# A change to a kernel

A Trainium2 kernel in Tile for eight cores. Each change is traced through the code before it is run; then its result is given, and at the end why.

## The inputs

From the reference program:

~~~python
D_MODEL = 4096
BATCH = 1
SEQ = 256
DEPTH = 1
POOL_WINDOWS = (2, 4, 8, 16)
POOL_GROUPS = 4
POOL_WIDTH = D_MODEL // 2
POOL_GROUP_DIM = POOL_WIDTH // POOL_GROUPS
HEAD_DIM = 128
N_Q_HEADS = D_MODEL // 256
N_KV_HEADS = N_Q_HEADS // 4
GQA_GROUP = N_Q_HEADS // N_KV_HEADS
NSA_WIDTH = N_Q_HEADS * HEAD_DIM
KV_WIDTH = N_KV_HEADS * HEAD_DIM
N_NSA_BRANCHES = 3
CMP_BLOCK = 32
CMP_STRIDE = 16
SLC_BLOCK = 64
SLC_TOPK = 16
WINDOW = 512
Q_BLOCK = 128
N_MERGE = 2
IN_WIDTHS = (POOL_WIDTH, POOL_WIDTH, NSA_WIDTH, NSA_WIDTH, KV_WIDTH, KV_WIDTH, KV_WIDTH, KV_WIDTH, KV_WIDTH, KV_WIDTH, N_NSA_BRANCHES * N_Q_HEADS, N_MERGE * D_MODEL)
IN_WIDTH = 2 * POOL_WIDTH + 2 * NSA_WIDTH + 6 * KV_WIDTH + N_NSA_BRANCHES * N_Q_HEADS + N_MERGE * D_MODEL
EPS = 1e-6
NEG_INF = -1e30
FORCED_SCORE = 1e6
kernel_name = 'hybrid_pool_nsa_gated_trunk'
_drawn_inputs = setup_float32
def setup_float32(seed: int = 0) -> dict:
    key = jax.random.key(0)
    ks = jax.random.split(key, 16)
    def nrm(k, shape, s):
        return jax.random.normal(k, shape, jnp.float32) * s
    return {
        'x': nrm(ks[0], (BATCH, SEQ, D_MODEL), 1.0),
        'norm_g': 1.0 + nrm(ks[1], (DEPTH, D_MODEL), 0.02),
        'w_in': nrm(ks[2], (DEPTH, D_MODEL, IN_WIDTH), D_MODEL ** -0.5),
        'merge_bias': nrm(ks[3], (DEPTH, N_MERGE, D_MODEL), 0.01),
        'pool_w': nrm(ks[4], (DEPTH, POOL_GROUPS, POOL_GROUP_DIM, POOL_GROUP_DIM), POOL_GROUP_DIM ** -0.5),
        'pool_scale': 1.0 + nrm(ks[5], (DEPTH, POOL_WIDTH), 0.1),
        'q_norm_g': 1.0 + nrm(ks[6], (DEPTH, HEAD_DIM), 0.02),
        'k_norm_g': 1.0 + nrm(ks[7], (DEPTH, N_NSA_BRANCHES, HEAD_DIM), 0.02),
        'cmp_pe': nrm(ks[8], (DEPTH, 2, CMP_BLOCK, HEAD_DIM), 0.1),
        'cmp_w1': nrm(ks[9], (DEPTH, 2, CMP_BLOCK * HEAD_DIM, HEAD_DIM), (CMP_BLOCK * HEAD_DIM) ** -0.5),
        'cmp_b1': nrm(ks[10], (DEPTH, 2, HEAD_DIM), 0.01),
        'cmp_w2': nrm(ks[11], (DEPTH, 2, HEAD_DIM, HEAD_DIM), HEAD_DIM ** -0.5),
        'w_pool_up': nrm(ks[12], (DEPTH, POOL_WIDTH, D_MODEL), POOL_WIDTH ** -0.5),
        'w_nsa_up': nrm(ks[13], (DEPTH, NSA_WIDTH, D_MODEL), NSA_WIDTH ** -0.5),
        'w_out': nrm(ks[14], (DEPTH, D_MODEL, D_MODEL), D_MODEL ** -0.5),
    }
def setup_float32(seed=0):
    import zlib
    import numpy as np
    out = dict(_drawn_inputs(seed))
    spreads = {}
    factors = {'norm_g': 6.14,
     'merge_bias': 36.201,
     'q_norm_g': 8.0,
     'k_norm_g': 8.0,
     'cmp_pe': 6.917,
     'cmp_b1': 27.772}
    for name, (base, spread) in spreads.items():
        noise = np.random.default_rng([zlib.crc32(name.encode()), seed]).standard_normal(out[name].shape)
        drawn = base * np.exp(spread * noise) if base else spread * noise
        out[name] = jnp.asarray(drawn.astype(out[name].dtype))
    for name, factor in factors.items():
        out[name] = (out[name] * factor).astype(out[name].dtype)
    return out
def setup_inputs():
    return {k: jnp.asarray(v).astype(jnp.bfloat16) for k, v in setup_float32(0).items()}
~~~

## The kernel

This version passes the check below.

~~~python
from contextlib import ExitStack
import ml_dtypes
import numpy as np
from concourse import bass, mybir
F32 = mybir.dt.float32
F16 = mybir.dt.float16
ENG = mybir.EngineType
BF = mybir.dt.bfloat16
ALU = mybir.AluOpType
ACTF = mybir.ActivationFunctionType
AX = mybir.AxisListType
EPS = 1e-6
NEG = -1e30
T = 256
KT = 32
C_PU, C_PZ, C_Q, C_NZ, C_KV, C_G, C_M = 0, 2048, 4096, 6144, 8192, 11264, 11312
FA, FP = 3, 5
POOLF0 = 4 * FA * 128
def input_shard_spec():
    return {}
def const_tables():
    p = np.arange(128)[:, None]
    f = np.zeros((4, 128, 4 + 2 + 512 + 32 + 128 + 5), np.float32)
    for h in range(4):
        for j in range(4):
            f[h, :, j] = 2.0 ** (-8.0 * (4 * h + j + 1) / 16)
    f[:, :, 4] = (np.arange(128) >= 31)[None]
    f[:, :, 5] = 1.0
    for t in range(2):
        tok = t * 128 + p
        key = np.arange(256)[None]
        f[:, :, 6 + t * 256:6 + (t + 1) * 256] = np.where(key <= tok, key - tok, NEG)
        end = np.arange(15)[None] * 16 + 31
        f[:, :, 518 + t * 16:518 + t * 16 + 15] = np.where(end <= tok, end - tok, NEG)
    f[:, :, 550:678] = np.eye(128)
    for h in range(4):
        for i in range(5):
            f[h, :, 678 + i] = 1.0 if (h * 5 + i) // 4 in (1, 3) else 0.0
    ident = np.eye(128).astype(ml_dtypes.bfloat16)
    a = np.zeros((4, 128, 2, 256), np.float64)
    for g, w in enumerate((2, 4, 8, 16)):
        for t in range(256):
            lo = max(t + 1 - w, 0)
            for s in range(lo, t + 1):
                a[g, s % 128, s // 128, t] += 1.0 / (t + 1 - lo)
            a[g, t % 128, t // 128, t] -= 1.0
    return f, ident, a.reshape(4, 128, 512).astype(ml_dtypes.bfloat16)
def kernel(tc, ins, outs):
    nc = tc.nc
    x = ins["x"][0]
    w_in = ins["w_in"][0]
    w_pu = ins["w_pool_up"][0]
    w_nu = ins["w_nsa_up"][0]
    w_o = ins["w_out"][0]
    out = outs[0][0]
    cf, cid, ca = const_tables()
    cf_d = nc.inline_tensor(cf, name="cf")
    cid_d = nc.inline_tensor(cid, name="cid")
    ca_d = nc.inline_tensor(ca, name="ca")
    with ExitStack() as es:
        P = es.enter_context(tc.sbuf_pool(name="main", bufs=1))
        xgT = P.tile([128, KT, T], BF, name="xgT")
        every = P.tile([128, 8, 4, T], BF, name="every")
        mine = P.tile([128, 4, T], BF, name="mine")
        yk = P.tile([128, 2 * 8 * FP * 128], BF, name="yk")
        yall = [yk[:, i * 5120:(i + 1) * 5120].rearrange("p (s a f) -> p s a f", s=8, a=FP) for i in range(2)]
        kvall = yk[:].bitcast(F16).rearrange("p (s u f) -> p s u f", s=8, u=5)
        kvunit = yk[:].bitcast(F16).rearrange("p (u f) -> p u f", u=40)
        ymine = [P.tile([128, FP, 128], BF, name=f"ymine{i}") for i in range(2)]
        osz = [(0, 0, 512), (1, 0, 256), (1, 256, 256)]
        xo = P.tile([128, 8192], BF, name="xo")
        xall = xo[:].rearrange("p (c t f) -> p c t f", c=8, t=2)
        oall = [xo[:, o * 8:(o + n) * 8].rearrange("p (r f) -> p r f", r=8) for o, n in ((0, 512), (512, 256), (768, 256))]
        omine = [P.tile([128, n], BF, name=f"omine{i}") for i, (_, _, n) in enumerate(osz)]
        kcall = P.tile([128, 8, 16], F16, name="kcall")
        kcmine = P.tile([128, 16], F16, name="kcmine")
        xres = P.tile([128, 2, 512], BF, name="xres")
        gvec = P.tile([32, 128], BF, name="gvec")
        gT = P.tile([128, 32], F32, name="gT")
        vecs = P.tile([128, 128], BF, name="vecs")
        vT = P.tile([128, 128], F32, name="vT")
        ident = P.tile([128, 128], BF, name="ident")
        identf = P.tile([128, 128], F32, name="identf")
        ss = P.tile([128, 2, 8], F32, name="ss")
        rstd = P.tile([128, 2], F32, name="rstd")
        rstd_bc = P.tile([128, T], F32, name="rstd_bc")
        mh = P.tile([128, 2, FP], F32, name="mh")
        th = P.tile([128, 2, FP, T], BF, name="th")
        pg = P.tile([128, FP, 128], F32, name="pg")
        mhalf = P.tile([128, 16], F32, name="mhalf")
        nc.vector.memset(mhalf[:], -0.5)
        nc.vector.memset(kcmine[:], 0.0)
        warm = P.tile([128, 512], BF, name="warm")
        nc.vector.memset(warm[:], 0.0)
        xc = [xall[:, c] for c in range(8)]
        def xload(c):
            nc.sync.dma_start(out=xc[c], in_=x[:, c * 512:(c + 1) * 512].rearrange("(t p) c -> p t c", p=128))
        nc.scalar.dma_start(out=gvec[:], in_=ins["norm_g"][0, :].rearrange("(k p) -> k p", p=128))
        nc.scalar.dma_start(out=ident[:], in_=cid_d[:, :])
        xload(0)
        xload(1)
        with tc.psum_pool(name="warmp", bufs=1) as WP:
            wps = WP.tile([128, 512], F32, name="wps")
            for i in range(9):
                nc.tensor.matmul(wps[:], lhsT=warm[:, 0:128], rhs=warm[:], start=True, stop=True)
        pid = nc.partition_id()
        h = pid // 2
        with tc.collective(replica_groups=[list(range(8))], sems=10,
                           shared_outs=[every[:], kcall[:], yk[:], xo[:]]) as cc:
            s_kc, s_gp, s_kv = cc.sems[0:3]
            s_y = cc.sems[3:5]
            s_o = cc.sems[5:8]
            s_gn = cc.sems[8:10]
            def program(attn):
                nf = FA if attn else FP
                f0 = h * (FA * 128) if attn else h * (FP * 128) + POOLF0
                with ExitStack() as st:
                    S = st.enter_context(tc.sbuf_pool(name="arm", bufs=1))
                    W = st.enter_context(tc.sbuf_pool(name="w", bufs=8))
                    TMP = st.enter_context(tc.sbuf_pool(name="tmp", bufs=2))
                    nmm = 4 if attn else 6
                    MM = st.enter_context(tc.psum_pool(name="mm", bufs=nmm))
                    MS = st.enter_context(tc.psum_pool(name="ms", bufs=8 - nmm))
                    st.enter_context(tc.manual_schedule(engines={ENG.PE, ENG.Activation, ENG.DVE, ENG.SP, ENG.Pool}))
                    def bank():
                        return MM.tile([128, 512], F32, name="mm", tag="mm")
                    def misc(dt=F32):
                        return MS.tile([128, 512 if dt == F32 else 1024], dt, name="ms", tag="ms")
                    def wtile():
                        return W.tile([128, 4096], BF, name="wt", tag="wt")
                    def chunks(n, ncol):
                        m = 4096 // ncol
                        return [(k, min(m, n - k)) for k in range(0, n, m)]
                    def rows(src, r0, nk, c0, ncol):
                        return src[r0:r0 + nk * 128, bass.ds(c0, ncol)].rearrange("(k p) c -> p k c", p=128)
                    def wload(src, r0, c0, ncol, nk):
                        v = wtile()[:, :nk * ncol].rearrange("p (k c) -> p k c", k=nk)
                        nc.sync.dma_start(out=v, in_=rows(src, r0, nk, c0, ncol))
                        return v
                    def fill(gen, n):
                        for _ in range(n):
                            if next(gen, None) is None:
                                return
                    def drain(gen):
                        for _ in gen:
                            pass
                    mb = ins["merge_bias"][0]
                    loads = [(1, ins["q_norm_g"][:, :]), (3, ins["k_norm_g"][0]), (2, ins["cmp_b1"][0])]
                    V_QG, V_KG, V_B1, V_PE, V_SC, V_MB = 0, 1, 4, 6, 38, 42
                    ci = 1 if attn else 0
                    loads += [(32, ins["cmp_pe"][0, ci])]
                    loads += [(4, ins["pool_scale"][0, bass.ds(h * 512, 512)].rearrange("(k p) -> k p", p=128))]
                    for m in range(2):
                        loads += [(nf, mb[m, bass.ds(f0, nf * 128)].rearrange("(k p) -> k p", p=128))]
                    r = 0
                    for n, src in loads:
                        nc.gpsimd.dma_start(out=vecs[r:r + n, :], in_=src)
                        r += n
                    nv = r
                    nc.gpsimd.dma_start(out=identf[:], in_=cf_d[0, :, 550:678])
                    if attn:
                        cst = S.tile([128, 683], F32, name="cst")
                        nc.gpsimd.dma_start(out=cst[:], in_=cf_d[bass.ds(h, 1), :, :].rearrange("o p c -> p (o c)"))
                    else:
                        am = S.tile([128, 2, 256], BF, name="am")
                        nc.gpsimd.dma_start(out=am[:].rearrange("p a b -> p (a b)"), in_=ca_d[bass.ds(h, 1), :, :].rearrange("o p c -> p (o c)"))
                    wc = []
                    c_first = (C_Q if attn else C_PU)
                    for c in range(8):
                        if c > 1:
                            xload(c)
                        if c % 2 == 0:
                            wc.append(wtile()[:].rearrange("p (k c) -> p k c", k=8))
                        nc.sync.dma_start(out=wc[-1][:, (c % 2) * 4:(c % 2) * 4 + 4, :], in_=rows(w_in, c * 512, 4, h * 512 + c_first, 512))
                    psv = misc(BF)
                    nc.tensor.transpose(psv[:, 0:32], gvec[:], ident[0:32, 0:32])
                    nc.vector.tensor_copy(gT[:], psv[:, 0:32])
                    def xtrans(c):
                        ps = misc(BF)
                        for k in range(4):
                            for t in range(2):
                                nc.tensor.transpose(ps[:, k * 256 + t * 128:k * 256 + t * 128 + 128], xc[c][:, t, k * 128:(k + 1) * 128], ident[:])
                        for k in range(4):
                            kt = c * 4 + k
                            if k % 2 == 0:
                                nc.vector.tensor_scalar(out=xgT[:, kt, :], in0=ps[:, k * 256:(k + 1) * 256], scalar1=gT[:, kt:kt + 1], scalar2=None, op0=ALU.mult)
                            else:
                                nc.scalar.activation(xgT[:, kt, :], ps[:, k * 256:(k + 1) * 256], ACTF.Copy, scale=gT[:, kt:kt + 1])
                    def xsq(c):
                        junk = TMP.tile([128, 512], BF, name="junk", tag="junk")
                        nc.scalar.activation(junk[:], xc[c][:, 0, :], ACTF.Square, accum_out=ss[:, 0, c:c + 1])
                        junk2 = TMP.tile([128, 512], BF, name="junk2", tag="junk2")
                        nc.vector.tensor_tensor_reduce(out=junk2[:], in0=xc[c][:, 1, :], in1=xc[c][:, 1, :], scale=1.0, scalar=0.0, op0=ALU.mult, op1=ALU.add, accum_out=ss[:, 1, c:c + 1])
                    def mm_t(acc, wk, kt, nb):
                        for i in range(nb):
                            nc.tensor.matmul(acc[i // 2][:, (i % 2) * 256:(i % 2) * 256 + 256], lhsT=wk[:, i * 128:(i + 1) * 128], rhs=xgT[:, kt, :],
                                             start=(kt == 0 and i % 2 == 0), stop=(kt == 31), skip_group_check=True)
                    def mm_tok(acc, wk, kt, ncol):
                        for t in range(2):
                            nc.tensor.matmul(acc[t][:, 0:ncol], lhsT=xgT[:, kt, t * 128:(t + 1) * 128], rhs=wk[:, 0:ncol], start=(kt == 0), stop=(kt == 31))
                    def half_of(acc, i):
                        return acc[i // 2][:, (i % 2) * 256:(i % 2) * 256 + 256]
                    acc = [misc(), misc()] if attn else [bank(), bank()]
                    xtrans(0)
                    xsq(0)
                    for c in range(8):
                        if c < 7:
                            xtrans(c + 1)
                            xsq(c + 1)
                        if c == 2:
                            psv = misc(BF)
                            nc.tensor.transpose(psv[:, :nv], vecs[:nv, :], ident[:nv, :nv])
                            nc.vector.tensor_copy(vT[:, :nv], psv[:, :nv])
                            nc.vector.tensor_scalar(out=mh[:, :, :nf], in0=vT[:, V_MB:V_MB + 2 * nf].rearrange("p (m f) -> p m f", m=2), scalar1=0.5, scalar2=None, op0=ALU.mult)
                        for k in range(4):
                            kt = c * 4 + k
                            (mm_t if attn else mm_tok)(acc, wc[c // 2][:, kt % 8, :], kt, 4 if attn else 512)
                    def group_t(src, src_c, ncol, post, parts=None):
                        nb = ncol // 128
                        acc = [bank() for _ in range((nb + 1) // 2)]
                        for k0, nk in chunks(32, ncol):
                            if parts is None:
                                wv = wload(src, k0 * 128, src_c, ncol, nk)
                            else:
                                wv = wtile()[:, :nk * ncol].rearrange("p (k c) -> p k c", k=nk)
                                for i, c0 in enumerate(parts):
                                    nc.sync.dma_start(out=wv[:, :, i * 128:(i + 1) * 128], in_=rows(src, k0 * 128, nk, c0, 128))
                            for k in range(nk):
                                mm_t(acc, wv[:, k, :], k0 + k, nb)
                                yield 1
                        for i in range(nb):
                            post(i, half_of(acc, i))
                    sz = S.tile([128, 4, T], F32, name="sz")
                    def post_z(i, ps):
                        zs = TMP.tile([128, T], F32, name="zs", tag="zs")
                        nc.vector.tensor_tensor(zs[:], ps, rstd_bc[:], op=ALU.mult)
                        tz = TMP.tile([128, T], F32, name="tz", tag="tz")
                        nc.scalar.activation(tz[:], zs[:], ACTF.Tanh, scale=0.5)
                        nc.vector.scalar_tensor_tensor(out=sz[:, i, :], in0=tz[:], scalar=1.0, in1=zs[:], op0=ALU.add, op1=ALU.mult)
                    def rstd_calc(zg):
                        s2 = S.tile([128, 2], F32, name="s2")
                        nc.vector.tensor_reduce(out=s2[:], in_=ss[:], axis=AX.X, op=ALU.add)
                        nc.vector.tensor_scalar(out=s2[:], in0=s2[:], scalar1=1.0 / 4096, scalar2=EPS, op0=ALU.mult, op1=ALU.add)
                        nc.gpsimd.tensor_tensor(rstd[:], s2[:], mhalf[:, 0:2], op=ALU.pow)
                        rb = S.tile([128, 2, 128], F32, name="rb")
                        for t in range(2):
                            nc.vector.tensor_copy(rb[:, t, :], rstd[:, t:t + 1].broadcast_to([128, 128]))
                        fill(zg, 12)
                        psr = misc()
                        for t in range(2):
                            nc.tensor.matmul(psr[:, t * 128:(t + 1) * 128], lhsT=rb[:, t, :], rhs=identf[:], start=True, stop=True)
                        nc.vector.tensor_copy(rstd_bc[:], psr[:, 0:256])
                    def mgroups():
                        for m in range(2):
                            def post_m(i, ps, m=m):
                                ms = TMP.tile([128, T], F32, name="ms_", tag="zs")
                                nc.vector.tensor_tensor(ms[:], ps, rstd_bc[:], op=ALU.mult)
                                nc.scalar.activation(th[:, m, i, :], ms[:], ACTF.Tanh, scale=0.5, bias=mh[:, m, i:i + 1])
                            yield from group_t(w_in, C_M + m * 4096 + f0, nf * 128, post_m)
                    def hidden(ckv):
                        Mt = S.tile([128, 32, 16], BF, name="Mt")
                        cv = ckv[:].rearrange("p (n l) -> p l n", l=16)
                        for hf in range(2):
                            nc.vector.tensor_tensor(Mt[:, hf * 16:(hf + 1) * 16, 0:15], cv[:, :, hf:hf + 15],
                                                    vT[:, V_PE + hf * 16:V_PE + hf * 16 + 16].rearrange("p (l o) -> p l o", o=1).broadcast_to([128, 16, 15]), op=ALU.add)
                        return Mt
                    def hidden_mm(Mt, w1):
                        psh = misc()
                        for l in range(32):
                            nc.tensor.matmul(psh[:, 0:15], lhsT=w1[:, l, :], rhs=Mt[:, l, 0:15], start=(l == 0), stop=(l == 31))
                        hs = S.tile([128, 16], F32, name="hs")
                        nc.vector.tensor_scalar(out=hs[:, 0:15], in0=psh[:, 0:15], scalar1=vT[:, V_B1 + ci:V_B1 + ci + 1], scalar2=None, op0=ALU.add)
                        ht = S.tile([128, 16], F32, name="ht")
                        nc.scalar.activation(ht[:, 0:15], hs[:, 0:15], ACTF.Tanh, scale=0.5)
                        nc.vector.tensor_scalar(out=ht[:, 0:15], in0=ht[:, 0:15], scalar1=0.5, scalar2=0.5, op0=ALU.mult, op1=ALU.add)
                        hid = S.tile([128, 16], BF, name="hid")
                        nc.vector.tensor_tensor(hid[:, 0:15], ht[:, 0:15], hs[:, 0:15], op=ALU.mult)
                        return hid
                    def w12():
                        w1 = wtile()[:].rearrange("p (l c) -> p l c", l=32)
                        nc.sync.dma_start(out=w1, in_=ins["cmp_w1"][0, ci].rearrange("(l p) c -> p l c", p=128))
                        w2 = S.tile([128, 128], BF, name="w2")
                        nc.sync.dma_start(out=w2[:], in_=ins["cmp_w2"][0, ci])
                        return w1, w2
                    kg = S.tile([128, 3], F32, name="kg")
                    if attn:
                        qh = S.tile([128, 4, T], BF, name="qh")
                        ql = S.tile([128, 4, T], BF, name="ql")
                        sq = S.tile([128, 4, T], BF, name="sq")
                        akv = [[bank(), bank()], [misc(), misc()]]
                        gt = S.tile([128, 2, 4, 3], F32, name="gt")
                        kvmine = S.tile([128, 5, 2, 128], F16, name="kvmine")
                        def kvgroup():
                            for k0, nk in chunks(32, 652):
                                wv = wtile()[:, :nk * 652].rearrange("p (k c) -> p k c", k=nk)
                                nc.sync.dma_start(out=wv[:, :, 0:640], in_=rows(w_in, k0 * 128, nk, h * 640 + C_KV + 512, 640))
                                nc.sync.dma_start(out=wv[:, :, 640:652], in_=rows(w_in, k0 * 128, nk, h * 12 + C_G, 12))
                                for k in range(nk):
                                    kt = k0 + k
                                    for t in range(2):
                                        for i, (c0, n) in enumerate(((0, 384), (384, 268))):
                                            nc.tensor.matmul(akv[i][t][:, 0:n], lhsT=xgT[:, kt, t * 128:(t + 1) * 128], rhs=wv[:, k, c0:c0 + n], start=(kt == 0), stop=(kt == 31))
                                    yield 1
                        def kvp(u, t):
                            return akv[0][t][:, u * 128:(u + 1) * 128] if u < 3 else akv[1][t][:, (u - 3) * 128:(u - 2) * 128]
                        for j in range(4):
                            a = half_of(acc, j)
                            nc.scalar.activation(sq[:, j, :], a, ACTF.Square)
                            nc.vector.tensor_copy(qh[:, j, :], a)
                            nc.vector.tensor_tensor(ql[:, j, :], a, qh[:, j, :], op=ALU.subtract)
                        kvg = kvgroup()
                        rstd_calc(kvg)
                        nc.vector.tensor_scalar(out=kg[:], in0=vT[:, V_KG:V_KG + 3], scalar1=vT[:, V_QG:V_QG + 1], scalar2=None, op0=ALU.mult)
                        r2 = S.tile([128, 2], F32, name="r2")
                        nc.vector.tensor_tensor(r2[:], rstd[:], rstd[:], op=ALU.mult)
                        rh = S.tile([128, 2], F32, name="rh")
                        nc.vector.tensor_scalar(out=rh[:], in0=rstd[:], scalar1=0.5, scalar2=None, op0=ALU.mult)
                        ones = S.tile([128, 1], BF, name="ones")
                        nc.vector.memset(ones[:], 1.0)
                        psn = misc()
                        for i in range(4):
                            for t in range(2):
                                nc.tensor.matmul(psn[:, i * 2 + t:i * 2 + t + 1], lhsT=sq[:, i, t * 128:(t + 1) * 128], rhs=ones[:], start=True, stop=True)
                        cn = S.tile([128, 4, 2], F32, name="cn")
                        cq = S.tile([128, 4, 2], F32, name="cq")
                        def rms_coef(dst, ssq, tmp, n, mul):
                            nc.vector.tensor_tensor(tmp, ssq, r2[:].rearrange("p (o b) -> p o b", o=1).broadcast_to([128, n, 2]), op=ALU.mult)
                            nc.vector.tensor_scalar(out=tmp, in0=tmp, scalar1=1.0 / 128, scalar2=EPS, op0=ALU.mult, op1=ALU.add)
                            nc.gpsimd.tensor_tensor(dst, tmp, mhalf[:, 0:n * 2].rearrange("p (a b) -> p a b", b=2), op=ALU.pow)
                        rms_coef(cq[:], psn[:, 0:8].rearrange("p (a b) -> p a b", b=2), cn[:], 4, None)
                        nc.vector.tensor_tensor(cq[:], cq[:], rstd[:].rearrange("p (o b) -> p o b", o=1).broadcast_to([128, 4, 2]), op=ALU.mult)
                        nc.vector.tensor_scalar(out=cq[:], in0=cq[:], scalar1=128.0 ** -0.5, scalar2=None, op0=ALU.mult)
                        bias = S.tile([128, 4, 512], F32, name="bias")
                        bc = S.tile([128, 4, 32], F32, name="bc")
                        for j in range(4):
                            nc.gpsimd.tensor_scalar(out=bc[:, j, :], in0=cst[:, 518:550], scalar1=cst[:, j:j + 1], scalar2=None, op0=ALU.mult)
                            nc.gpsimd.tensor_scalar(out=bias[:, j, :], in0=cst[:, 6:518], scalar1=cst[:, j:j + 1], scalar2=None, op0=ALU.mult)
                        drain(kvg)
                        ksq = S.tile([128, 5, 2], F32, name="ksq")
                        for u in range(5):
                            junk = TMP.tile([128, 512], BF, name="junk", tag="junk")
                            nc.scalar.activation(junk[:, 0:128], kvp(u, 0), ACTF.Square, accum_out=ksq[:, u, 0:1])
                            kcp = TMP.tile([128, T], F32, name="kcp", tag="zs")
                            nc.vector.tensor_copy(kcp[:, 0:128], kvp(u, 1))
                            junk2 = TMP.tile([128, 512], BF, name="junk2", tag="junk2")
                            nc.vector.tensor_tensor_reduce(out=junk2[:, 0:128], in0=kcp[:, 0:128], in1=kcp[:, 0:128], scale=1.0, scalar=0.0, op0=ALU.mult, op1=ALU.add, accum_out=ksq[:, u, 1:2])
                        for t in range(2):
                            nc.scalar.activation(gt[:, t, :, :].rearrange("p a b -> p (a b)"), akv[1][t][:, 256:268], ACTF.Tanh, scale=rh[:, t:t + 1])
                        nc.vector.tensor_scalar(out=gt[:], in0=gt[:], scalar1=0.5, scalar2=0.5, op0=ALU.mult, op1=ALU.add)
                        kn = S.tile([128, 5, 2], F32, name="kn")
                        ck = S.tile([128, 5, 2], F32, name="ck")
                        rms_coef(ck[:], ksq[:], kn[:], 5, None)
                        nc.vector.tensor_scalar(out=ck[:], in0=ck[:], scalar1=-1.0, scalar2=None, op0=ALU.add)
                        nc.vector.tensor_tensor(ck[:], ck[:], cst[:, 678:683].rearrange("p (a o) -> p a o", o=1).broadcast_to([128, 5, 2]), op=ALU.mult)
                        for t in range(2):
                            nc.vector.tensor_scalar(out=ck[:, :, t], in0=ck[:, :, t], scalar1=1.0, scalar2=rstd[:, t:t + 1], op0=ALU.add, op1=ALU.mult)
                        for u in range(5):
                            nc.scalar.activation(kvmine[:, u, 0, :], kvp(u, 0), ACTF.Copy, scale=ck[:, u, 0:1])
                            nc.vector.tensor_scalar(out=kvmine[:, u, 1, :], in0=kvp(u, 1), scalar1=ck[:, u, 1:2], scalar2=None, op0=ALU.mult)
                        cc.remote_dma_broadcast_einops(kvall, kvmine[:].rearrange("p u t f -> p u (t f)"), remote_sem=s_kv, repeat="R p u f -> S p R u f")
                        drain(group_t(w_in, h * 512 + C_NZ, 512, post_z))
                        w1, w2 = w12()
                        mg = mgroups()
                        fill(mg, 4)
                        cc.wait_inc(s_kv, 8, acquire=[kvall])
                        cc.wait_inc(s_kc, 8, acquire=[kcall[:]])
                        kcT = S.tile([128, 1, 16], F16, name="kcT")
                        nc.vector.tensor_copy(kcT[:], kcall[:, bass.ds(h * 2 + 1, 1), :])
                        kv = S.tile([128, 5, T], F16, name="kv")
                        for p, e in ((1, 0), (3, 1), (0, 0), (2, 1), (4, 0)):
                            g = h + 4 * p
                            src = kvunit[:, bass.ds(g + (g // 5) * 5, 1), :].rearrange("p o f -> p (o f)")
                            if e == 0:
                                nc.vector.tensor_copy(kv[:, p, :], src)
                            else:
                                nc.scalar.copy(kv[:, p, :], src)
                        identh = S.tile([128, 128], F16, name="identh")
                        nc.vector.tensor_copy(identh[:], ident[:])
                        def qk(ps, j, t, rhs):
                            nc.tensor.matmul(ps, lhsT=qh[:, j, t * 128:(t + 1) * 128], rhs=rhs, start=True, stop=False)
                            nc.tensor.matmul(ps, lhsT=ql[:, j, t * 128:(t + 1) * 128], rhs=rhs, start=False, stop=True)
                        psS = misc()
                        for j in range(4):
                            for t in range(2):
                                o = (j * 2 + t) * 16
                                qk(psS[:, o:o + 15], j, t, kcT[:, 0, 0:15])
                        pkt = misc(F16)
                        for i, p in enumerate((1, 3, 0)):
                            for t in range(2):
                                nc.tensor.transpose(pkt[:, i * 256 + t * 128:i * 256 + t * 128 + 128], kv[:, p, t * 128:(t + 1) * 128], identh[:])
                        kT = S.tile([128, 2, T], F16, name="kT")
                        for i in range(2):
                            nc.vector.tensor_scalar(out=kT[:, i, :], in0=pkt[:, i * 256:(i + 1) * 256], scalar1=kg[:, 1 + i:2 + i], scalar2=None, op0=ALU.mult)
                        cvv = S.tile([128, T], BF, name="cvv")
                        nc.scalar.copy(cvv[:], pkt[:, 512:768])
                        sc = S.tile([128, 4, 2, 16], F32, name="sc")
                        for j in range(4):
                            for t in range(2):
                                o = (j * 2 + t) * 16
                                nc.vector.scalar_tensor_tensor(out=sc[:, j, t, 0:15], in0=psS[:, o:o + 15], scalar=cq[:, j, t:t + 1], in1=bc[:, j, t * 16:t * 16 + 15], op0=ALU.mult, op1=ALU.add)
                        scv = sc[:].rearrange("p j t n -> p (j t) n")[:, :, 0:15]
                        mc = S.tile([128, 8], F32, name="mc")
                        nc.vector.tensor_reduce(out=mc[:], in_=scv, axis=AX.X, op=ALU.max)
                        nc.vector.tensor_tensor(scv, scv, mc[:].rearrange("p (a o) -> p a o", o=1).broadcast_to([128, 8, 15]), op=ALU.subtract)
                        nc.scalar.activation(scv, scv, ACTF.Exp)
                        fill(mg, 6)
                        sbs = {}
                        def stA(j):
                            for t in range(2):
                                K = 128 * (t + 1)
                                ps = misc()
                                v = ps[:, 0:2 * K].rearrange("p (b k) -> p b k", b=2)
                                for b in range(2):
                                    qk(v[:, b, :], j, t, kT[:, b, 0:K])
                                sbs[j, t] = v
                        def stB1(j):
                            for t in range(2):
                                K = 128 * (t + 1)
                                sb = TMP.tile([128, 2, K], F32, name="sb", tag=f"sb{t}")
                                nc.vector.scalar_tensor_tensor(out=sb[:], in0=sbs[j, t], scalar=cq[:, j, t:t + 1],
                                                               in1=bias[:, j:j + 1, t * 256:t * 256 + K].broadcast_to([128, 2, K]), op0=ALU.mult, op1=ALU.add)
                                nm = TMP.tile([128, 2], F32, name="nm", tag=f"nm{t}")
                                nc.vector.tensor_reduce(out=nm[:], in_=sb[:], axis=AX.X, op=ALU.max, negate=True)
                                sums = TMP.tile([128, 2], F32, name="sums", tag=f"sums{t}")
                                for b in range(2):
                                    nc.scalar.activation(sb[:, b, :], sb[:, b, :], ACTF.Exp, bias=nm[:, b:b + 1], accum_out=sums[:, b:b + 1])
                                sbs[j, t] = (sb, sums)
                        def stB2(j):
                            for t in range(2):
                                K = 128 * (t + 1)
                                sb, sums = sbs[j, t]
                                nc.vector.reciprocal(sums[:], sums[:])
                                nc.vector.tensor_tensor(sums[:], sums[:], gt[:, t, j, 1:3], op=ALU.mult)
                                pb = TMP.tile([128, 2, K], BF, name="pb", tag=f"pb{t}")
                                for b in range(2):
                                    nc.vector.tensor_scalar(out=pb[:, b, :], in0=sb[:, b, :], scalar1=sums[:, b:b + 1], scalar2=None, op0=ALU.mult)
                                sbs[j, t] = pb
                        def stC(j):
                            pt = misc(BF)
                            for t in range(2):
                                pb = sbs[j, t]
                                for b in range(2):
                                    for kb_ in range(t + 1):
                                        o = b * 384 + (t * 128 if kb_ == 0 else 256)
                                        nc.tensor.transpose(pt[:, o:o + 128], pb[:, b, kb_ * 128:(kb_ + 1) * 128], ident[:])
                                nc.tensor.transpose(pt[0:15, 768 + t * 128:768 + (t + 1) * 128], pcb[:, j * 2 + t, 0:15], ident[:])
                            ptb = TMP.tile([128, 1024], BF, name="ptb", tag="ptb")
                            nc.scalar.copy(ptb[:, 0:768], pt[:, 0:768])
                            nc.scalar.copy(ptb[0:15, 768:1024], pt[0:15, 768:1024])
                            sbs[j] = ptb
                        def stD(j):
                            ptb = sbs[j]
                            po = misc()
                            nc.tensor.matmul(po[:, 0:256], lhsT=vc[0:15, :], rhs=ptb[0:15, 768:1024], start=True, stop=False)
                            for b in range(2):
                                nc.tensor.matmul(po[:, 0:256], lhsT=kv[:, 2 + 2 * b, 0:128], rhs=ptb[:, b * 384:b * 384 + 256], start=False, stop=False)
                                nc.tensor.matmul(po[:, 128:256], lhsT=kv[:, 2 + 2 * b, 128:256], rhs=ptb[:, b * 384 + 256:b * 384 + 384], start=False, stop=(b == 1))
                            nc.vector.scalar_tensor_tensor(out=mine[:, j, :], in0=po[:, 0:256], scalar=0.5, in1=sz[:, j, :], op0=ALU.mult, op1=ALU.mult)
                        stA(0)
                        stB1(0)
                        Mt = hidden(cvv)
                        fill(mg, 4)
                        sm = S.tile([128, 8], F32, name="sm")
                        nc.vector.tensor_reduce(out=sm[:], in_=scv, axis=AX.X, op=ALU.add)
                        nc.vector.reciprocal(sm[:], sm[:])
                        smv = sm[:].rearrange("p (j t) -> p j t", t=2)
                        for t in range(2):
                            nc.vector.scalar_tensor_tensor(out=smv[:, :, t], in0=smv[:, :, t], scalar=cst[:, 4 + t:5 + t], in1=gt[:, t, :, 0], op0=ALU.mult, op1=ALU.mult)
                        pcb = S.tile([128, 8, 16], BF, name="pcb")
                        nc.vector.tensor_tensor(pcb[:, :, 0:15], scv, sm[:].rearrange("p (a o) -> p a o", o=1).broadcast_to([128, 8, 15]), op=ALU.mult)
                        stB2(0)
                        stA(1)
                        stB1(1)
                        hid = hidden_mm(Mt, w1)
                        fill(mg, 4)
                        psc = misc()
                        nc.tensor.matmul(psc[0:15, 0:128], lhsT=hid[:, 0:15], rhs=w2[:], start=True, stop=True)
                        vc = S.tile([16, 128], BF, name="vc")
                        nc.vector.tensor_copy(vc[0:15, :], psc[0:15, 0:128])
                        for j in range(4):
                            stC(j)
                            if j < 3:
                                stB2(j + 1)
                            if j < 2:
                                stA(j + 2)
                                stB1(j + 2)
                            fill(mg, 5)
                            stD(j)
                            if j % 2 == 1:
                                cc.remote_dma_broadcast_einops(every[:, :, j - 1:j + 1, :], mine[:, j - 1:j + 1, :], remote_sem=s_gn[j // 2], repeat="R p a f -> S p R a f")
                        drain(mg)
                    else:
                        u = S.tile([128, 2, 512], BF, name="u")
                        zg = group_t(w_in, h * 512 + C_PZ, 512, post_z)
                        rstd_calc(zg)
                        nc.vector.tensor_scalar(out=kg[:], in0=vT[:, V_KG:V_KG + 3], scalar1=vT[:, V_QG:V_QG + 1], scalar2=None, op0=ALU.mult)
                        sch = S.tile([128, 4], F32, name="sch")
                        nc.vector.tensor_scalar(out=sch[:], in0=vT[:, V_SC:V_SC + 4], scalar1=0.5, scalar2=None, op0=ALU.mult)
                        for t in range(2):
                            nc.scalar.activation(u[:, t, :], acc[t][:], ACTF.Copy, scale=rstd[:, t:t + 1])
                        drain(zg)
                        ckk = S.tile([128, T], BF, name="ckk")
                        def post_k(i, ps):
                            nc.vector.tensor_tensor(ckk[:], ps, rstd_bc[:], op=ALU.mult)
                        kgp = group_t(w_in, None, 128, post_k, parts=(h * 128 + C_KV,))
                        w1, w2 = w12()
                        pw = S.tile([128, 4, 512], BF, name="pw")
                        nc.sync.dma_start(out=pw[:], in_=ins["pool_w"][0, bass.ds(h, 1), :, :].rearrange("o (k p) c -> p (o k) c", p=128))
                        mT = S.tile([128, 4, T], BF, name="mT")
                        for fb in range(4):
                            ps = misc()
                            nc.tensor.matmul(ps[:, 0:256], lhsT=u[:, 0, fb * 128:(fb + 1) * 128], rhs=am[:, 0, :], start=True, stop=False)
                            nc.tensor.matmul(ps[:, 128:256], lhsT=u[:, 1, fb * 128:(fb + 1) * 128], rhs=am[:, 1, 128:256], start=False, stop=True)
                            nc.vector.tensor_copy(mT[:, fb, :], ps[:, 0:256])
                            fill(kgp, 8)
                        drain(kgp)
                        Mt = hidden(ckk)
                        for ob in range(4):
                            ps = misc()
                            for k in range(4):
                                nc.tensor.matmul(ps[:, 0:256], lhsT=pw[:, k, ob * 128:(ob + 1) * 128], rhs=mT[:, k, :], start=(k == 0), stop=(k == 3))
                            nc.vector.scalar_tensor_tensor(out=mine[:, ob, :], in0=ps[:, 0:256], scalar=sch[:, ob:ob + 1], in1=sz[:, ob, :], op0=ALU.mult, op1=ALU.mult)
                        cc.wait_inc(s_kv, 8, acquire=[kvall])
                        seen = S.tile([128, 4], F16, name="seen")
                        nc.gpsimd.tensor_copy(seen[:], kvall[:, 0::2, 0, 0])
                        cc.remote_dma_broadcast_einops(every[:], mine[:], remote_sem=s_gp, repeat="R p a f -> S p R a f")
                        hid = hidden_mm(Mt, w1)
                        mg = mgroups()
                        fill(mg, 4)
                        psc = misc()
                        nc.tensor.matmul(psc[0:15, 0:128], lhsT=hid[:, 0:15], rhs=w2[:], start=True, stop=True)
                        kcf = S.tile([16, 128], F32, name="kcf")
                        ks2 = S.tile([16, 2], F32, name="ks2")
                        nc.scalar.activation(kcf[0:15, :], psc[0:15, 0:128], ACTF.Square, accum_out=ks2[0:15, 0:1])
                        nc.vector.tensor_scalar(out=ks2[0:15, 0:1], in0=ks2[0:15, 0:1], scalar1=1.0 / 128, scalar2=EPS, op0=ALU.mult, op1=ALU.add)
                        nc.gpsimd.tensor_tensor(ks2[0:15, 1:2], ks2[0:15, 0:1], mhalf[0:15, 0:1], op=ALU.pow)
                        kcb = S.tile([16, 128], F32, name="kcb")
                        nc.vector.tensor_scalar(out=kcb[0:15, :], in0=psc[0:15, 0:128], scalar1=ks2[0:15, 1:2], scalar2=None, op0=ALU.mult)
                        fill(mg, 4)
                        pst = misc()
                        nc.tensor.transpose(pst[:, 0:15], kcb[0:15, :], identf[0:15, 0:15])
                        nc.vector.tensor_scalar(out=kcmine[:, 0:15], in0=pst[:, 0:15], scalar1=kg[:, 0:1], scalar2=None, op0=ALU.mult)
                        cc.remote_dma_broadcast_einops(kcall[:], kcmine[:], remote_sem=s_kc, repeat="R p f -> S p R f")
                        cc.wait_inc(s_kc, 8, acquire=[kcall[:]])
                        drain(mg)
                    upw = []
                    for src in (w_pu, w_nu):
                        for k0, nk in chunks(16, nf * 128):
                            v = wload(src, k0 * 128, f0, nf * 128, nk)
                            upw += [v[:, k, :] for k in range(nk)]
                    wout = [wload(w_o, kc * 1024, pid * 512, 512, 8) for kc in range(4)]
                    nc.sync.dma_start(out=xres[:], in_=x[:, bass.ds(pid * 512, 512)].rearrange("(t p) c -> p t c", p=128))
                    cc.wait_inc(s_gp, 8, acquire=[every[:, 1::2]])
                    for i in range(2):
                        cc.wait_inc(s_gn[i], 8, acquire=[every[:, 0::2, 2 * i:2 * i + 2]])
                    for half in range(2):
                        hs_ = slice(half * 128, half * 128 + 128)
                        bk = [bank() for _ in range(nf)]
                        for b in range(nf):
                            for kt in range(16):
                                nc.tensor.matmul(bk[b][:, 0:128], lhsT=upw[kt][:, b * 128:(b + 1) * 128], rhs=every[:, 2 * (kt // 4) + 1, kt % 4, hs_], start=(kt == 0), stop=(kt == 15))
                            nc.vector.scalar_tensor_tensor(out=pg[:, b, :], in0=th[:, 0, b, hs_], scalar=1.0, in1=bk[b][:, 0:128], op0=ALU.add, op1=ALU.mult)
                        for b in range(nf):
                            for kt in range(16):
                                nc.tensor.matmul(bk[b][:, 128:256], lhsT=upw[16 + kt][:, b * 128:(b + 1) * 128], rhs=every[:, 2 * (kt // 4), kt % 4, hs_], start=(kt == 0), stop=(kt == 15))
                            yt = TMP.tile([128, 128], F32, name="yt", tag="yt")
                            nc.vector.scalar_tensor_tensor(out=yt[:], in0=th[:, 1, b, hs_], scalar=1.0, in1=bk[b][:, 128:256], op0=ALU.add, op1=ALU.mult)
                            nc.vector.tensor_tensor(ymine[half][:, b, :], yt[:], pg[:, b, :], op=ALU.add)
                        cc.remote_dma_broadcast_einops(yall[half][:, :, 0:nf, :], ymine[half][:, 0:nf, :], remote_sem=s_y[half], repeat="R p a f -> S p R a f")
                        cc.wait_inc(s_y[half], 16, acquire=[yall[half]])
                    for oi, (half, c0, ncol) in enumerate(osz):
                        ps = bank()
                        for kt in range(32):
                            if kt < 4 * FA:
                                slot, b = 2 * (kt // FA), kt % FA
                            else:
                                slot, b = 2 * ((kt - 4 * FA) // FP) + 1, (kt - 4 * FA) % FP
                            nc.tensor.matmul(ps[:, 0:ncol], lhsT=yall[half][:, slot, b, :], rhs=wout[kt // 8][:, kt % 8, c0:c0 + ncol], start=(kt == 0), stop=(kt == 31))
                        nc.vector.scalar_tensor_tensor(out=omine[oi][:], in0=ps[:, 0:ncol], scalar=0.5, in1=xres[:, half, c0:c0 + ncol], op0=ALU.mult, op1=ALU.add)
                        cc.remote_dma_broadcast_einops(oall[oi], omine[oi][:], remote_sem=s_o[oi], repeat="R p f -> S p R f")
                        cc.wait_inc(s_o[oi], 16, acquire=[oall[oi]])
            with tc.If(pid % 2 == 0) as cmp:
                program(True)
            with cmp.Else():
                program(False)
        for oi, (half, c0, ncol) in enumerate(osz):
            nc.sync.dma_start(out=out[half * 128:half * 128 + 128, :].rearrange("p (r f) -> p r f", r=8)[:, :, c0:c0 + ncol], in_=oall[oi])
~~~

## The check

Each version is built for the chip and then run in the instruction-level simulator with its race detector on. The run must end, and the outputs must be finite and agree with the reference within bounds. A version can fail by a data race, a semaphore race, a deadlock, NaN or inf, wrong values, a read of memory that it has not written, or a refusal by the build. The simulator fills memory that was never written with NaN and refuses most reads of bytes that still belong to an earlier tile. Tile gives a tile its slot at its first write; tiles of one tag take their slots in the order in which the code first writes them, while other ready work may be reordered; a deadlock over slots is found when the kernel is built. The race detector takes semaphore waits and drains, with what follows from them, as order. Queue order serves between TensorE's matmuls and transposes, except in the row-tile case below; on another engine it does not order a compute instruction's write after an earlier compute instruction's read, whatever the distance. It also counts as data races, when nothing orders them, two engines on one PSUM bank and 32-partition quadrant, reads included; two matmuls from different row tiles of one tiling mode into one bank and quadrant; and two Pool instructions in which different Q7 cores both read or both write the same 16 partitions, the cores being counted from each operand's start partition. A wait on an engine's compute instruction covers its earlier compute instructions. Most reads of SBUF or PSUM bytes last written under another tensor's name are refused, padding included.

## Change 1, to the kernel above

~~~diff
--- before.py
+++ after.py
@@ -207,7 +207,7 @@
                         if c < 7:
                             xtrans(c + 1)
                             xsq(c + 1)
-                        if c == 2:
+                        if c == 6:
                             psv = misc(BF)
                             nc.tensor.transpose(psv[:, :nv], vecs[:nv, :], ident[:nv, :nv])
                             nc.vector.tensor_copy(vT[:, :nv], psv[:, :nv])
@@ -333,8 +333,8 @@
                         bias = S.tile([128, 4, 512], F32, name="bias")
                         bc = S.tile([128, 4, 32], F32, name="bc")
                         for j in range(4):
-                            nc.gpsimd.tensor_scalar(out=bc[:, j, :], in0=cst[:, 518:550], scalar1=cst[:, j:j + 1], scalar2=None, op0=ALU.mult)
-                            nc.gpsimd.tensor_scalar(out=bias[:, j, :], in0=cst[:, 6:518], scalar1=cst[:, j:j + 1], scalar2=None, op0=ALU.mult)
+                            nc.vector.tensor_scalar(out=bc[:, j, :], in0=cst[:, 518:550], scalar1=cst[:, j:j + 1], scalar2=None, op0=ALU.mult)
+                            nc.vector.tensor_scalar(out=bias[:, j, :], in0=cst[:, 6:518], scalar1=cst[:, j:j + 1], scalar2=None, op0=ALU.mult)
                         drain(kvg)
                         ksq = S.tile([128, 5, 2], F32, name="ksq")
                         for u in range(5):
@@ -502,31 +502,13 @@
                         ckk = S.tile([128, T], BF, name="ckk")
                         def post_k(i, ps):
                             nc.vector.tensor_tensor(ckk[:], ps, rstd_bc[:], op=ALU.mult)
-                        kgp = group_t(w_in, None, 128, post_k, parts=(h * 128 + C_KV,))
+                        drain(group_t(w_in, None, 128, post_k, parts=(h * 128 + C_KV,)))
                         w1, w2 = w12()
-                        pw = S.tile([128, 4, 512], BF, name="pw")
-                        nc.sync.dma_start(out=pw[:], in_=ins["pool_w"][0, bass.ds(h, 1), :, :].rearrange("o (k p) c -> p (o k) c", p=128))
-                        mT = S.tile([128, 4, T], BF, name="mT")
-                        for fb in range(4):
-                            ps = misc()
-                            nc.tensor.matmul(ps[:, 0:256], lhsT=u[:, 0, fb * 128:(fb + 1) * 128], rhs=am[:, 0, :], start=True, stop=False)
-                            nc.tensor.matmul(ps[:, 128:256], lhsT=u[:, 1, fb * 128:(fb + 1) * 128], rhs=am[:, 1, 128:256], start=False, stop=True)
-                            nc.vector.tensor_copy(mT[:, fb, :], ps[:, 0:256])
-                            fill(kgp, 8)
-                        drain(kgp)
                         Mt = hidden(ckk)
-                        for ob in range(4):
-                            ps = misc()
-                            for k in range(4):
-                                nc.tensor.matmul(ps[:, 0:256], lhsT=pw[:, k, ob * 128:(ob + 1) * 128], rhs=mT[:, k, :], start=(k == 0), stop=(k == 3))
-                            nc.vector.scalar_tensor_tensor(out=mine[:, ob, :], in0=ps[:, 0:256], scalar=sch[:, ob:ob + 1], in1=sz[:, ob, :], op0=ALU.mult, op1=ALU.mult)
-                        cc.wait_inc(s_kv, 8, acquire=[kvall])
-                        seen = S.tile([128, 4], F16, name="seen")
-                        nc.gpsimd.tensor_copy(seen[:], kvall[:, 0::2, 0, 0])
-                        cc.remote_dma_broadcast_einops(every[:], mine[:], remote_sem=s_gp, repeat="R p a f -> S p R a f")
-                        hid = hidden_mm(Mt, w1)
                         mg = mgroups()
                         fill(mg, 4)
+                        hid = hidden_mm(Mt, w1)
+                        fill(mg, 3)
                         psc = misc()
                         nc.tensor.matmul(psc[0:15, 0:128], lhsT=hid[:, 0:15], rhs=w2[:], start=True, stop=True)
                         kcf = S.tile([16, 128], F32, name="kcf")
@@ -536,11 +518,29 @@
                         nc.gpsimd.tensor_tensor(ks2[0:15, 1:2], ks2[0:15, 0:1], mhalf[0:15, 0:1], op=ALU.pow)
                         kcb = S.tile([16, 128], F32, name="kcb")
                         nc.vector.tensor_scalar(out=kcb[0:15, :], in0=psc[0:15, 0:128], scalar1=ks2[0:15, 1:2], scalar2=None, op0=ALU.mult)
-                        fill(mg, 4)
+                        fill(mg, 5)
                         pst = misc()
                         nc.tensor.transpose(pst[:, 0:15], kcb[0:15, :], identf[0:15, 0:15])
                         nc.vector.tensor_scalar(out=kcmine[:, 0:15], in0=pst[:, 0:15], scalar1=kg[:, 0:1], scalar2=None, op0=ALU.mult)
                         cc.remote_dma_broadcast_einops(kcall[:], kcmine[:], remote_sem=s_kc, repeat="R p f -> S p R f")
+                        pw = S.tile([128, 4, 512], BF, name="pw")
+                        nc.sync.dma_start(out=pw[:], in_=ins["pool_w"][0, bass.ds(h, 1), :, :].rearrange("o (k p) c -> p (o k) c", p=128))
+                        cc.wait_inc(s_kv, 8, acquire=[kvall])
+                        nc.gpsimd.tensor_copy(mine[:, 3, 0:4], kvall[:, 0::2, 0, 0])
+                        mT = S.tile([128, 4, T], BF, name="mT")
+                        for fb in range(4):
+                            ps = misc()
+                            nc.tensor.matmul(ps[:, 0:256], lhsT=u[:, 0, fb * 128:(fb + 1) * 128], rhs=am[:, 0, :], start=True, stop=False)
+                            nc.tensor.matmul(ps[:, 128:256], lhsT=u[:, 1, fb * 128:(fb + 1) * 128], rhs=am[:, 1, 128:256], start=False, stop=True)
+                            nc.vector.tensor_copy(mT[:, fb, :], ps[:, 0:256])
+                            fill(mg, 2)
+                        fill(mg, 4)
+                        for ob in range(4):
+                            ps = misc()
+                            for k in range(4):
+                                nc.tensor.matmul(ps[:, 0:256], lhsT=pw[:, k, ob * 128:(ob + 1) * 128], rhs=mT[:, k, :], start=(k == 0), stop=(k == 3))
+                            nc.vector.scalar_tensor_tensor(out=mine[:, ob, :], in0=ps[:, 0:256], scalar=sch[:, ob:ob + 1], in1=sz[:, ob, :], op0=ALU.mult, op1=ALU.mult)
+                        cc.remote_dma_broadcast_einops(every[:], mine[:], remote_sem=s_gp, repeat="R p a f -> S p R a f")
                         cc.wait_inc(s_kc, 8, acquire=[kcall[:]])
                         drain(mg)
                     upw = []
~~~

### Trace

1. Hunks in order.
 - Hunk 1 moves the `psv`/`vT`/`mh` block from `c == 2` to `c == 6`. It touches the tag `ms`, `vecs`, `vT` and `mh`.
 - Hunk 2 moves eight `tensor_scalar` writes of `bc` and `bias` from GpSimd to VectorE (attention arm).
 - Hunk 3 (pool arm) drains the `ckk` group at once, starts `mg` earlier, and moves `pw`, `mT`, the `mine` products, the `s_kv` wait and the `s_gp` broadcast behind the `s_kc` broadcast. `seen` goes, and the GpSimd copy now writes `mine[:, 3, 0:4]`.

2. Hunk 1: does anything read `vT` or `mh` before trip 6? Inside the loop the other statements are `xtrans`, `xsq` and the matmuls, which read `gT`, `xc`, `wc` and `xgT`. The first readers come after the loop: `kg` reads `vT`, `hidden` reads `vT[:, V_PE...]`, and `post_m` reads `mh`. The block still runs once, since c runs 0..7.

3. Slots of `ms` around trip 6. In the attention arm there are 4 banks, two held by `acc = [misc(), misc()]`, so two rotate. In the pool arm `nmm` = 6 leaves 2, and both rotate. Trip 6 writes `xtrans(7)`'s tile and then `psv`. `xtrans(7)` is evacuated by VectorE and ScalarE copies listed before `psv`, and `psv` by one VectorE copy right after it. In the attention arm tag order could matter if rotation were strictly cyclic over held slots, but `acc` was already held when `psv` stood at trip 2, and every trip up to 6 adds a tile past it, so moving one tile changes no holder. No slot waits on a later instruction.

4. Hunk 2: are the operands legal? `cst` is fp32 SBUF, the `[P, 1]` pointer `cst[:, j:j + 1]` is fp32, and the outputs are fp32 SBUF. All start at partition 0, so no quadrant differs. `cst` is filled by a DMA that Tile tracks. The readers are the `scalar_tensor_tensor` calls into `sc` and `sb`, also VectorE. The Trainium skill says program order alone does not make a read after a write safe on VectorE; under Tile those waits are generated from the dependencies. Arithmetic stays an fp32 multiply, and NEG times a slope of at most 2^-0.5 stays finite.

5. Hunk 3, weight slots. Tag `wt` has 8 slots. Tiles 1-4 are `wc`; 5-8 are `zg` (512 columns, 8 rows of tiles each); 9 is the `ckk` weight (32 x 128); 10 is `w1`; then come the `mg` tiles, 640 columns with 6 k-tiles each.
 - `w1` is written before `mg` tile 11. By the time `hidden_mm` runs, 4 `mg` steps have used only tile 11.
 - The slot of tile 10 is wanted again by tile 18, the eighth `mg` tile. Steps before `pst` total 4 + 3 + 5 = 12, which is tiles 11 and 12, so `hidden_mm` is far ahead of that.
 - The `pw` load follows on the SP queue behind tiles 11 and 12, whose slots belonged to `wc[2]` and `wc[3]`, long finished. Nothing blocks it.

6. PSUM `mm`, 6 banks in the pool arm. First-written order: `acc` 1, 2; `zg` 3, 4; `ckk` 5; the first merge group 6, 7, 8; the second 9, 10, 11. Tiles 7 and 8 need the `acc` banks, read by the two `u` activations, which precede `drain(zg)`. Tiles 9 to 11 need `zg`'s and `ckk`'s banks, already read by `post_z` and `post_k`. The steps are 12, then 4 x 2 = 8, then 4: 24 of the first group's 32, so the second group starts only in `drain(mg)`. No cycle forms.

7. PSUM `ms`, 2 banks in the pool arm: `psh`, `psc`, `pst`, four `mT` tiles, four `mine` tiles. `psc` is read twice, by Square and by the `kcb` scaling, both before `pst` appears. `pst` takes `psh`'s bank, read by `hs`. The first `mT` tile takes `psc`'s bank. For fb = 0 the copy to `mT` follows its two matmuls; fb = 3 and ob = 3 are alike. Each tile is read before a second successor needs it.

8. Do the moved reads find written bytes? `Mt = hidden(ckk)` follows the drain that runs `post_k`. `mg` is bound before the first `fill(mg, ...)`. `u`, `am`, `sch` and `sz` are all written earlier, and `pw` is loaded before the `ob` loop. `kcmine` column 15 still comes from the opening memset.

9. The new GpSimd copy: `mine[:, 3, 0:4]` is [128, 4] bf16 and `kvall[:, 0::2, 0, 0]` is [128, 4] fp16, slots 0, 2, 4, 6. GpSimd touches only SBUF here. Those slots are the attention cores, which send `kvmine`; the read stands behind `cc.wait_inc(s_kv, 8, acquire=[kvall])`. Does the copied junk survive? At ob = 3 `out=mine[:, ob, :]` writes all 256 columns of row 3, so the four elements are replaced. The copy is listed first, so Tile orders the VectorE write after it. Neighbouring GpSimd work is the `pow` from partition 0, so Q7 cores keep their own partitions.

10. Removed protection: what did the wait plus `seen` hold? `yk` is both `kvall` and `yall`, so another core's y broadcast must not land on a core whose kv data is still arriving or being read. Senders of y first wait `s_gp` to 8. In the new order the chain on a pool core is: `s_kv` reaches 8, the GpSimd copy reads `kvall`, the ob = 3 product waits for that copy, the broadcast reads `mine` and then raises `s_gp`. Thus the `s_gp` increment follows both the arrival and the read, by data dependence. On attention cores `s_gn` follows the uses of `kv`, unchanged.

11. Could the waits close a circle across cores? Attention sends `kvmine` before waiting on `s_kv` and `s_kc`. Pool now sends `kcmine` before its first wait, which is on `s_kv`. Then it sends `s_gp`, and only then waits for `s_kc`. The ob = 3 product stalls VectorE until kv arrives, but that needs nothing from the pool arm. Each semaphore keeps its senders and counts: four senders reach 8, as 16 serves eight senders for `s_y`.

12. Is the earlier kc broadcast safe at its receivers? `kcall` has its own bytes, is not aliased, and its only writers are these broadcasts; attention reads it after `s_kc`. The kv broadcast was already sent with no prior wait, so the internals of the collective's entry, not printed here, are asked for nothing new in kind.

13. Weighing: slots, banks, operands and waits all close. The riskiest new access is the GpSimd copy into `mine`, closed by `out=mine[:, ob, :]` at ob = 3, which both overwrites the junk and carries the `s_kv` order into the `s_gp` broadcast. The forecast is a pass; the remaining doubt lies in the collective helpers' unseen bodies.

Verdict before the run: it passes the check (chance of passing: 87 in 100).

### Result

The version passed the check.

## Why change 1 passed

A near version failed with a data race:

~~~text
concourse.bass_interp.WorkerRaceCondition: Worker process crashed during simulation: 2 (exit code 1), 4 (exit code 1), 6 (exit code 1), 8 (exit code 1)
Worker 2 raised bass_rust.RaceCondition: Multi-core race on yk_100: prior op issued by core 1, current op issued by core 0 (detected on core 1)
WRITE(yk_100) without proper synchronization with prior op READ(yk_100) which is core 1 Pool instruction #17, but this WRITE is only synchronized with core 1 Pool instructions through #16.
Prior Instruction I-2529 :  PL TensorCopy wait:S[collective_2_88]>=8 out=[dt.float16@seen_2528_set:[[4, 128], [1, 4]]] in=[dt.float16@yk_100_set:[[10240, 128], [2560, 4]]]  update:S[Pool_88]++1 layer=timed_kernel
[cut]
~~~

From that version to this one:

~~~diff
--- before.py
+++ after.py
@@ -526,4 +526,6 @@
                         pw = S.tile([128, 4, 512], BF, name="pw")
                         nc.sync.dma_start(out=pw[:], in_=ins["pool_w"][0, bass.ds(h, 1), :, :].rearrange("o (k p) c -> p (o k) c", p=128))
+                        cc.wait_inc(s_kv, 8, acquire=[kvall])
+                        nc.gpsimd.tensor_copy(mine[:, 3, 0:4], kvall[:, 0::2, 0, 0])
                         mT = S.tile([128, 4, T], BF, name="mT")
                         for fb in range(4):
@@ -539,7 +541,4 @@
                                 nc.tensor.matmul(ps[:, 0:256], lhsT=pw[:, k, ob * 128:(ob + 1) * 128], rhs=mT[:, k, :], start=(k == 0), stop=(k == 3))
                             nc.vector.scalar_tensor_tensor(out=mine[:, ob, :], in0=ps[:, 0:256], scalar=sch[:, ob:ob + 1], in1=sz[:, ob, :], op0=ALU.mult, op1=ALU.mult)
-                        cc.wait_inc(s_kv, 8, acquire=[kvall])
-                        seen = S.tile([128, 4], F16, name="seen")
-                        nc.gpsimd.tensor_copy(seen[:], kvall[:, 0::2, 0, 0])
                         cc.remote_dma_broadcast_einops(every[:], mine[:], remote_sem=s_gp, repeat="R p a f -> S p R a f")
                         cc.wait_inc(s_kc, 8, acquire=[kcall[:]])
~~~

The most fragile place is the reuse of `yk`: `kvall` and `yall` share its bytes, so a peer's y push must come after the Pool read of `kvall`. `cc.wait_inc` itself executes nothing; the Pool copy carries the wait for 8, four senders adding 2 each.

In the passing version that copy writes `mine[:, 3, 0:4]`. The `ob = 3` product rewrites those bytes and so waits for the copy. The broadcast that raises `s_gp` reads `mine`, and every y sender's matmuls read `every` only after `s_gp`. The chain therefore reaches each remote writer.

The near version copied into `seen`, which nothing reads. Its message names that copy, core 1 Pool instruction #17, against core 0's write to `yk`, synchronized only through #16, likely the `pow`. The later broadcast did not order the copy.

In the original kernel the same `seen` copy stood before the `pow` on `ks2`. `kcb` waits for that `pow`, which covers earlier Pool work, and the order travelled on through `s_kc`, the attention arm and `s_gn`. The change moved the `pow` ahead. The deciding rule, that a wait on a compute instruction covers it and its engine's earlier compute instructions but not a later one, comes from the check's text and the message.

On a chip. No chip run of this version is shown, and a pass in the simulator leaves that open.

The trace in hindsight. The forecast was right. Step 10 decided it: the order runs from the copy through the `ob = 3` product into `s_gp`, which is the link the near version lacks.

Step 11 is false in "and only then waits for `s_kc`": `cc.wait_inc` executes nothing, and no pool-arm line reads `kcall`, so nothing there is held; the count is waited for at the kernel's end. The absence of a circle still stands.

The counts recompute: 12 steps fill tiles 11 and 12, 24 of 32 steps precede `drain(mg)`, and four senders at 2 make 8.

Step 12 leaned on the unprinted entry of the collective; the pass shows no race reported there.

To carry over. When a copy exists only to prove that data arrived before its buffer is reused by peers, and neighbouring work is moved, check that something the outgoing signal depends on waits for that copy or for a later compute instruction on its engine.
